# A change to a kernel

A Trainium2 kernel in raw Bass. Each change is traced through the code before it is run; then its result is given, and at the end why.

## The inputs

From the reference program:

~~~python
D_MODEL = 1024
BATCH = 1
SEQ = 1024
DEPTH = 2
DEC_BATCH = 8
DEC_SEQ = 8
PAST_LEN = 2048
PAGE_SIZE = 128
N_EVEN = (DEPTH + 1) // 2
N_ODD = DEPTH // 2
HEAD_DIM = 64
NSA_HEADS = 8
NSA_KV_HEADS = 2
NSA_GROUP = NSA_HEADS // NSA_KV_HEADS
CMP_BLOCK = 64
SEL_BLOCK = CMP_BLOCK
CMP_HIDDEN = 64
SEL_TOPK = 16
NSA_WINDOW = 512
SEL_FORCE = 1.0e4
SSM_HEADS = 8
SSM_HEAD_DIM = 64
SSM_D_INNER = SSM_HEADS * SSM_HEAD_DIM
SSM_GROUPS = 2
SSM_STATE = 128
SSM_CONV = 4
SSM_CHUNK = 128
SSM_CONV_DIM = SSM_D_INNER + 2 * SSM_GROUPS * SSM_STATE
SWA_HEADS = 16
SWA_KV_HEADS = 2
SWA_GROUP = SWA_HEADS // SWA_KV_HEADS
SWA_WINDOW = 128
FFN_HIDDEN = -(-8 * D_MODEL // (3 * 256)) * 256
Q_BLK = 128
RMS_EPS = 1e-6
NSA_WIDTH = NSA_HEADS * HEAD_DIM
NSA_KV_WIDTH = 2 * NSA_KV_HEADS * HEAD_DIM
EVEN_SPLITS = (NSA_WIDTH, NSA_KV_WIDTH, NSA_KV_WIDTH, NSA_KV_WIDTH, 3 * NSA_HEADS, SSM_D_INNER, SSM_CONV_DIM, SSM_HEADS)
EVEN_PROJ = sum(EVEN_SPLITS)
F32 = jnp.float32
~~~

The reference program's inputs, by name, type and shape:

~~~text
x_prompt: float32 [1, 1024, 1024]
x_sample: float32 [8, 8, 1024]
cache_nsa_cmp_kv: float32 [1, 160, 128, 2, 2, 64]
cache_nsa_slc_kv: float32 [1, 160, 128, 2, 2, 64]
state_nsa_win_kv: float32 [1, 8, 512, 2, 2, 64]
state_ssm: float32 [1, 8, 8, 64, 128]
state_ssm_conv: float32 [1, 8, 3, 1024]
state_swa_kv: float32 [1, 8, 128, 2, 2, 64]
page_table: int32 [8, 16]
norm_mix: float32 [2, 1024]
norm_ffn: float32 [2, 1024]
norm_final: float32 [1024]
w_in_even: float32 [1, 1024, 2848]
w_out_even: float32 [1, 1024, 1024]
cmp_pe_k: float32 [1, 64, 64]
cmp_w1_k: float32 [1, 64, 64, 64]
cmp_w2_k: float32 [1, 64, 64]
cmp_pe_v: float32 [1, 64, 64]
cmp_w1_v: float32 [1, 64, 64, 64]
cmp_w2_v: float32 [1, 64, 64]
ssm_conv_w: float32 [1, 4, 1024]
ssm_conv_b: float32 [1, 1024]
ssm_dt_bias: float32 [1, 8]
ssm_a_log: float32 [1, 8]
ssm_d: float32 [1, 8]
ssm_norm: float32 [1, 512]
w_in_odd: float32 [1, 1024, 1280]
w_out_odd: float32 [1, 1024, 1024]
swa_sinks: float32 [1, 16]
w_gate_up: float32 [2, 1024, 5632]
w_down: float32 [2, 2816, 1024]
~~~

## The kernel

This version passes the check below. Parts that the changes do not touch are left out, as marked.

~~~python
from contextlib import ExitStack
import numpy as np
import concourse.bass as bass
from concourse import mybir
F32 = mybir.dt.float32
F32R = mybir.dt.float32r
I32 = mybir.dt.int32
ALU = mybir.AluOpType
ACT = mybir.ActivationFunctionType
AX_X = mybir.AxisListType.X
P = 128
HALF = 64
D_MODEL = 1024
KC = D_MODEL // P
SEQ = 1024
NB = 8
DL = 8
TS = NB * DL
T = SEQ + TS
PT = SEQ // P
NT = PT + 1
# ... lines 22 to 26 left out
G = 2
# ... lines 28 to 35 left out
SH = 8
# ... lines 37 to 54 left out
WCOL = 256
# ... lines 56 to 142 left out
        self.engine, self.sem, self.n = engine, sem, 0
# ... lines 144 to 147 left out
def build(nc, d, const):
    ctx = ExitStack()
    with ctx:
# ... lines 151 to 153 left out
        def sem(name):
            if name not in sems:
                sems[name] = ctx.enter_context(nc.semaphore(name))
            return sems[name]
# ... lines 158 to 174 left out
        def at(start, *shape, parts=P):
            size = int(np.prod(shape))
            v = arena[0:parts, start:start + size]
            if len(shape) == 2:
                v = v.rearrange("p (a b) -> p a b", a=shape[0])
            if len(shape) == 3:
                v = v.rearrange("p (a b c) -> p a b c", a=shape[0], b=shape[1])
            if len(shape) == 4:
                v = v.rearrange("p (a b c e) -> p a b c e", a=shape[0], b=shape[1], c=shape[2])
            return v
        xT = at(x0, KC, T)
        hT = at(h0, KC, T)
        kv2 = 4096
# ... lines 188 to 203 left out
        ident = sb("ident", [P, P])
        ones = sb("ones", [P, P])
        cols = sb("cols", [P, 84])
        row40 = sb("row40", [1, 40])
# ... lines 208 to 212 left out
        rtok = sb("rtok", [P, NT])
# ... lines 214 to 216 left out
        gd = sb("gd", [P, NT, 32])
        gates = gd[:, :, 0:24]
        sinks = sb("sinks", [P, R1, G])
        sink_col = sb("sink_col", [P, 1])
# ... lines 221 to 225 left out
        ps = ctx.enter_context(nc.psum_tensor("ps", [P, 8, 512], F32))
# ... lines 227 to 243 left out
        for m in range(1, 3):
            c = COL_KV + m * WCOL
            panels.append(lambda w, c=c: [(w[:, :, :], w_in0[:, :, c:c + WCOL])])
        for m in range(4):
            c = COL_X + m * WCOL
            panels.append(lambda w, c=c: [(w[:, :, :], w_in0[:, :, c:c + WCOL])])
        def query_panel(src, heads, rp):
            def pieces(w):
                out = []
                for r in range(2):
                    for g in range(G):
                        c = (g * heads + 2 * rp + r) * HD
                        out.append((w[:, :, r * P + g * HD:r * P + g * HD + HD], src[:, :, c:c + HD]))
# ... lines 257 to 260 left out
        for m in range(2):
            c = COL_Z + m * WCOL
            panels.append(lambda w, c=c: [(w[:, :, :], w_in0[:, :, c:c + WCOL])])
        PROJ0 = len(panels)
        dense = []
        def out_panel0(m):
            src = d["w_out_even"][0]
            def pieces(w):
                n = slice(m * WCOL, (m + 1) * WCOL)
                out = [(w[g * HD:(g + 1) * HD, 0:R0, :],
                        src[g * 256:(g + 1) * 256, n].rearrange("(r e) n -> e r n", e=HD)) for g in range(G)]
                return out + [(w[:, R0:, :], src[512:1024, n].rearrange("(c p) n -> p c n", p=P))]
            return pieces
        def out_panel1(m):
            src = d["w_out_odd"][0]
            def pieces(w):
                n = slice(m * WCOL, (m + 1) * WCOL)
                return [(w[g * HD:(g + 1) * HD, :, :],
                         src[g * 512:(g + 1) * 512, n].rearrange("(r e) n -> e r n", e=HD)) for g in range(G)]
            return pieces
        def down_cols(f, e):
            return KC * WCOL // (e - f)
        def ffn_panels(l):
            for kind, f, e in FSTEPS:
# ... lines 285 to 289 left out
                for c in range(0, D_MODEL, n):
# ... lines 291 to 303 left out
        w_kv0 = at(w0 - 256, KC, WCOL + 32)
# ... lines 305 to 352 left out
        LANDED = 32
        ROWS = (1 + PT + 80, 48)
        xg = [at(o, m + SHIFT, 256) for o, m in zip((kv0, kv0 + 2176), ROWS)]
# ... lines 356 to 362 stand in the diff
        conv_out = at(3072, 1, 1024, parts=(NB + 1) * XPAD)[:, 0]
        rows84 = at(40192, 1, P, parts=84)[:, 0]
        sinkx = at(40320, 1, P, parts=1)[:, 0]
# ... lines 366 to 369 left out
        pe_hid = cst[:, 712:714]
# ... lines 371 to 375 left out
        adt = cst[:, 624:624 + NT * SH].rearrange("p (i h) -> p i h", h=SH)
# ... lines 377 to 385 left out
        m_de = [small[:, 8 * k:8 * k + 8] for k in range(2)]
        m_all = [small[:, 16 + 8 * k:24 + 8 * k] for k in range(2)]
        s0_in = at(z0, NB, 4, SN)
# ... lines 389 to 401 stand in the diff
            "w2_in": [(w2[0:HD, 0], d["cmp_w2_k"][0]), (w2[HD:, 0], d["cmp_w2_k"][0]),
                      (w2[0:HD, 1], d["cmp_w2_v"][0]), (w2[HD:, 1], d["cmp_w2_v"][0])],
            "pe_in": [(xg[0][b * BLK:(b + 1) * BLK, 1 + PT, kv * P + g * HD:kv * P + (g + 1) * HD], d[n][0])
# ... lines 405 to 413 left out
        def load(e, name, after=None):
            if after:
                e.wait_ge(stage_end, END[after])
            for dst, src in loads[name]:
                e.dma_start(dst, src).then_inc(sem(name), 16)
        def loaded(e, name):
            e.wait_ge(sem(name), 16 * len(loads[name]))
        stores = [0]
        def store(e, dst, src):
            stores[0] += 1
            e.dma_start(dst, src).then_inc(stored, 16)
        def rows(x):
            return x.rearrange("t a g e -> t (a g e)")
        def tile_n(i):
            return P if i < PT else TS
        def toks(i):
            return slice(i * P, i * P + tile_n(i))
        rs_flat = rstd[:].rearrange("p a b -> p (a b)")[:, 0:T]
        PIECES = [("kv", m, i) for m in range(3) for i in range(NT)]
        for kind, units in (("x", XC), ("q", R0), ("z", R0)):
            PIECES += [(kind, u, j) for u in range(units) for j in range(len(SPLIT))]
        FIRST = {kind: [p[0] for p in PIECES].index(kind) for kind in ("kv", "x", "q", "z")}
        def piece_bank(p):
            return 4 + p % 4 if p < FIRST["q"] else 6 + p % 2
        def by_act(p):
            kind, _, i = PIECES[p]
            return kind in "xqz" or kind == "kv" and i % 2 == 0
        def evictions(p):
            return sum(by_act(o) == by_act(p) for o in range(p + 1))
# ... lines 443 to 451 stand in the diff
            e.wait_ge(sem(f"front_{engine}"), FRONT_STEPS[engine].index(name) + 1)
        def x_loaded(e, i):
            e.wait_ge(sem(f"x_in{(i + 1) // 2}"), 16 if i == 0 else 32)
        class Pieces:
# ... lines 456 to 460 left out
            def one(self):
# ... lines 462 to 467 left out
                if before:
                    piece_evicted(pe, before[-1])
                out = ps[:, piece_bank(p)]
                for k in range(KC):
                    if kind == "kv":
                        n = WCOL if u else WCOL + 32
                        mm = nc.tensor.matmul(out[0:tile_n(i), 0:n], hT[:, k, toks(i)], self.w[:, k, 0:n],
                                              start=k == 0, stop=k == KC - 1)
                    else:
                        a, b = SPLIT[i]
                        mm = nc.tensor.matmul(out[:, 0:b - a], self.w[:, k, u % 2 * P:(u % 2 + 1) * P], hT[:, k, a:b],
                                              start=k == 0, stop=k == KC - 1)
                mm.then_inc(sem("piece"), 1)
                if kind in "xqz" and u % 2 == 1 and i == len(SPLIT) - 1 or kind == "kv" and i == NT - 1:
                    self.E.free_panel(sem("piece"), p + 1)
# ... lines 483 to 488 stand in the diff
                    self.n += 1
                    if by_act(p) != self.act:
                        continue
                    self.e.wait_ge(sem("piece"), p + 1)
                    done = sem("piece_out_act" if self.act else "piece_out_dve")
                    copy = nc.scalar.copy if self.act else nc.vector.tensor_copy
                    src = ps[:, piece_bank(p)]
                    if kind in "xqz":
                        a, b = SPLIT[i]
                        src = src[:, 0:b - a]
# ... lines 499 to 507 stand in the diff
                        copy(zT[:, u, a:b], src).then_inc(done, 1)
                    elif b > SEQ:
                        copy(xbc[:, u, XPAD + a:XPAD + SEQ], src[:, 0:SEQ - a])
                        copy(tail[:, u, :, XPAD:], src[:, SEQ - a:].rearrange("p (b t) -> p b t", b=NB)).then_inc(done, 1)
                    else:
                        copy(xbc[:, u, XPAD + a:XPAD + b], src).then_inc(done, 1)
        def front_pe(pe, E):
            loaded(pe, "ident_in")
            piece = Pieces(pe, E)
# ... lines 517 to 557 stand in the diff
                hidden_pe(pe, q)
            loaded(pe, "conv_in")
            for c in range(XC):
                nc.tensor.transpose(ps[:, 2, c * 24:(c + 1) * 24], conv_in[:, c * P:(c + 1) * P], ident[0:24, 0:24])
            step_wait(pe, "dve", "adt")
            nc.tensor.matmul(ps[:, 2, 192:192 + PT * SH], causal, adt[:, 0:PT].rearrange("p i h -> p (i h)"),
# ... lines 564 to 569 stand in the diff
            piece(4)
            values_pe(pe, 0)
            piece(5)
            step_wait(pe, "dve", "blocks0")
# ... lines 574 to 581 left out
            step_wait(pe, "dve", "packed")
            for c in range(XC):
                mm = nc.tensor.transpose(ps[0:27, 4 + c // 4, (c % 4) * P:(c % 4 + 1) * P], conv_pack[:, c], ident[:])
            mm.then_inc(sem("front_pe"), 1)
            step_wait(pe, "dve", "blocks1")
# ... lines 587 to 607 left out
        def keys_pe(pe, batch):
            m = ROWS[batch]
            step_wait(pe, "act", f"hidden{batch}")
# ... lines 611 to 616 left out
            mm.then_inc(sem("front_pe"), 1)
        def values_pe(pe, batch):
            first, last = BATCH[batch]
            step_wait(pe, "dve", f"keys{batch}")
            for s in range((last - first) // NPAGE):
                mm = nc.tensor.transpose(ps[0:NCB, 2 + s // 4, (s % 4) * P:(s % 4 + 1) * P],
                                         vcT[batch][:, s * NCB:(s + 1) * NCB], ident[:])
            mm.then_inc(sem("front_pe"), 1)
        def front_dve(dve, E):
            v, ch = nc.vector, E.chain
# ... lines 627 to 673 stand in the diff
            v.tensor_copy(dtok[:, 0:PT, 8:16], ps[:, 2, 192:192 + PT * SH].rearrange("p (i h) -> p i h", h=SH))
            v.tensor_copy(dtok[0:TS, PT, 8:16], ps[0:TS, 2, 256:256 + SH])
            v.memset(xbc[:, :, 0:XPAD], 0.0)
            v.tensor_copy(tail[:, :, :, 0:XPAD], ps[:, 2, 0:192].rearrange("p (c b k) -> p c b k", c=XC, b=NB))\
                .then_inc(sem("front_dve"), 1)
# ... lines 679 to 686 left out
            step_wait(dve, "pe", "conv_out_tr")
            for h in range(2):
                i = v.tensor_copy(conv_out[:, h * 512:(h + 1) * 512], ps[0:27, 4 + h])
            i.then_inc(sem("front_dve"), 1)
            ssm_dve(dve, E)
        def softplus_dve(dve, E):
# ... lines 693 to 695 left out
            ch(v.tensor_tensor(x, gd[:, :, 24:32], dt_bias.unsqueeze(1).to_broadcast([P, NT, SH]), ALU.add))
            ch(v.tensor_scalar(e, x, -1.0, None, ALU.mult))
            v.tensor_tensor(e, e, x, ALU.max).then_inc(sem("front_dve"), 1)
            v.tensor_scalar(dt, x, 0.0, None, ALU.max)
            step_wait(dve, "act", "exp_dt")
            ch(v.tensor_scalar(e2, e, 2.0, None, ALU.add))
            ch(v.reciprocal(e2, e2))
# ... lines 703 to 709 left out
            v.scalar_tensor_tensor(out=adt, in0=dt, scalar=-1.0, in1=a_exp.unsqueeze(1).to_broadcast([P, NT, SH]),
                                   op0=ALU.mult, op1=ALU.mult).then_inc(sem("front_dve"), 1)
        def conv_parts(c):
            for part in range(2):
                out = acc[c % 2][:, 0:SEQ] if part == 0 else acc[c % 2][:, SEQ:].rearrange("p (b t) -> p b t", b=NB)
                taps = [xbc[:, c, k:k + SEQ] if part == 0 else tail[:, c, :, k:k + DL] for k in range(CONV)]
                yield out, taps
        def taps_dve(dve, E, c):
            v = nc.vector
            dve.wait_ge(sem("conv_first"), c + 1)
            v.tensor_copy(conv_pack[:, c, 0:XPAD], xbc[:, c, SEQ:SEQ + XPAD])
            i = v.tensor_copy(conv_pack[:, c, XPAD:27].rearrange("p (b k) -> p b k", b=NB), tail[:, c, :, DL:DL + XPAD])
            if c == XC - 1:
                i.then_inc(sem("front_dve"), 1)
            for k in range(1, CONV):
                w = cols[:, CONV_W + k * XC + c:CONV_W + k * XC + c + 1]
# ... lines 726 to 730 left out
        def keys_dve(dve, E, batch):
            v = nc.vector
            m, (first, last) = ROWS[batch], BATCH[batch]
            step_wait(dve, "pe", f"w2{batch}")
# ... lines 735 to 737 left out
            if batch == 0:
                v.tensor_copy(kcp.rearrange("p (n b) -> p n b", b=2), got[:, 0, 1:1 + PT])
                for b in range(2):
                    v.tensor_copy(vcp.rearrange("p (h n b) -> p h n b", h=8, b=2)[:, :, :, b],
                                  got[:, 1, 1:1 + PT, 1 - b].unsqueeze(1).to_broadcast([P, 8, PT]))
            for b in range(2):
                i = v.tensor_copy(vcT[batch].rearrange("p (n b) -> p n b", b=2)[:, :, b], got[:, 1, r:r + n, 1 - b])
            i.then_inc(sem("front_dve"), 1)
        def values_dve(dve, E, batch):
            s0, s1 = BATCH[batch][0] // NPAGE, BATCH[batch][1] // NPAGE
            step_wait(dve, "pe", f"values{batch}")
            for k, s in enumerate(range(s0, s1, 4)):
                e = min(s + 4, s1)
# ... lines 751 to 756 stand in the diff
            nc.scalar.activation(small[:, 63:64], eps_c[:], ACT.Sqrt)
            evict = Evict(act, True)
            def root(i):
                n = tile_n(i)
                x_loaded(act, i)
                E.chain(nc.scalar.activation(sq_junk[0:n], xin[i][0:n], ACT.Square, accum_out=rtok[0:n, i:i + 1]))
# ... lines 763 to 781 stand in the diff
            for p in range(NT, FIRST["x"]):
                evict()
                if p == 2 * NT - 4:
                    loaded(act, "table_in")
# ... lines 786 to 792 left out
            piece_evicted(act, NT - 2)
# ... lines 794 to 796 left out
            step_wait(act, "dve", "tails")
            for c in range(XC):
                evict(3)
                piece_evicted(act, FIRST["x"] + 3 * c + 2)
                for out, taps in conv_parts(c):
                    i = nc.scalar.activation(out, taps[0], ACT.Identity, scale=cols[:, CONV_W + c:CONV_W + c + 1],
                                             bias=cols[:, CONV_B + c:CONV_B + c + 1])
# ... lines 804 to 813 left out
        def hidden_act(act, batch):
            act.wait_ge(sem("w1_used"), (batch + 1) * W1_CHUNKS)
            step_wait(act, "dve", "pe_hid")
            for kv in range(2):
                i = nc.scalar.activation(hid[batch][:, kv], ps[:, kv, 0:2 * ROWS[batch]], ACT.Gelu_apprx_tanh,
                                         bias=pe_hid[:, kv:kv + 1])
# ... lines 820 to 822 left out
        def lay_rows(E, dst, src):
            E.chain(nc.gpsimd.tensor_copy(by_element(dst), src.rearrange("p i (k g e) -> p (i k) g e", k=2, g=G)))
# ... lines 825 to 831 left out
            for i in range(p, p + n, SHIFT):
                lay_rows(E, page_rows(batch, i, SHIFT), page_rows(batch, i + SHIFT, SHIFT))
        def front_pool(pool, E):
# ... lines 835 to 842 stand in the diff
            pool.dma_start(rows(d["cmp_prompt"][0, 0]).rearrange("(i p) n -> p i n", p=P), cmp_raw)\
                .then_inc(sem("conv_stored"), 16)
            pool.dma_start(d["cmp_sample"][0].rearrange("b t a g e -> (b t) (a g e)"), cmp_new).then_inc(sem("conv_stored"), 16)
# ... lines 846 to 858 left out
            piece_evicted(pool, 3 * NT - 1)
            piece_evicted(pool, 3 * NT - 2)
            store(pool, rows(d["slc_prompt"][0, 0]).rearrange("(i p) n -> p i n", p=P), kvt[:, 0:PT, 0:256])
            store(pool, d["slc_sample"][0].rearrange("b t a g e -> (b t) (a g e)"), kvt[0:TS, PT, 0:256])
            store(pool, rows(d["win_prompt"][0, 0]).rearrange("(i p) n -> p i n", p=P), kvt[:, 4:PT, 256:512])
            for b in range(NB):
                store(pool, rows(d["win_sample"][0, b])[WIN0 - DL:], kvt[b * DL:(b + 1) * DL, PT, 256:512])
# ... lines 866 to 875 left out
            step_wait(pool, "dve", "conv_out")
# ... lines 877 to 907 left out
        def front_sp(sp, weights):
            load(sp, "ident_in")
            for i in range(NT):
                src = d["x_prompt"][0, i * P:(i + 1) * P] if i < PT else d["x_sample"].rearrange("b t n -> (b t) n")
                sp.dma_start(xin[i][0:tile_n(i)], src).then_inc(sem(f"x_in{(i + 1) // 2}"), 16)
                if i == 2:
                    weights(1)
            loaded(sp, "table_in")
# ... lines 916 to 922 stand in the diff
            cache_pages(sp, 0, 42, 53)
            cache_pages(sp, 0, 64, 72)
            weights(SLOTS + 2)
# ... lines 926 to 931 left out
            load(sp, "ssm_state_in")
            load(sp, "cmp_bias_in")
            weights(PROJ0)
            sp.wait_ge(sem("piece"), len(PIECES))
            load(sp, "bias_in")
        def order_of(c):
            return 0 if c == PT else c + 1
        def ssm_pe(pe, E, piece):
            def before(c):
                n, t, k = tile_n(c), toks(c), order_of(c)
# ... lines 942 to 944 left out
                for j in range(4):
                    nc.tensor.transpose(ps[0:n, 0, j * P:(j + 1) * P], xc[:, j, t], ident[:])
                for g in range(G):
                    nc.tensor.transpose(ps[0:n, 1, g * P:(g + 1) * P], xc[:, 4 + g, t], ident[:])
                    nc.tensor.matmul(ps[0:n, 1, 256 + g * P:256 + g * P + n], xc[:, 4 + g, t], xc[:, 6 + g, t],
                                     start=True, stop=True)
                if c == PT:
                    nc.tensor.matmul(ps[0:TS, 1, 320:328], last_tok, dtok[0:TS, PT, 8:16], start=True, stop=True)
                    for h in range(SH):
                        j = h // 2
                        nc.tensor.matmul(ps[h % 2 * HD:(h % 2 + 1) * HD, 1, 448 + 8 * j:456 + 8 * j],
                                         adt[0:TS, PT, h:h + 1].to_broadcast([TS, HD]), own_seq, start=True, stop=True)
                for h in range(SH):
                    mm = nc.tensor.matmul(ps[:, 2 + h // 4, (h % 4) * n:(h % 4 + 1) * n],
                                          adt[0:n, c, h:h + 1].to_broadcast([n, P]), causal if c < PT else causal8,
# ... lines 960 to 964 left out
            step_wait(pe, "dve", "conv_out")
            loaded(pe, "ssm_state_in")
# ... lines 967 to 969 left out
            for b in range(NB + 1):
                if b < NB:
                    for j in range(4):
                        mm = nc.tensor.transpose(ps[:, 4 * (1 - b % 2), j * P:(j + 1) * P], s0_in[:, b, j], ident[:])
# ... lines 974 to 985 left out
            step_wait(pe, "dve", "own_rows")
# ... lines 987 to 1019 left out
            for j in range(4):
                mm = nc.tensor.transpose(ps[:, 4, j * P:(j + 1) * P], m_st[:, 2 * j:2 * j + 2], ident[:])
            mm.then_inc(sem("front_pe"), 1)
        def scores_pe(pe):
            for p in range(FIRST["z"] - 2, FIRST["z"]):
                piece_evicted(pe, p)
            for i in range(PT):
                for r in range(R0):
                    for g in range(G):
                        o = (i * R0 + r) * PCB
                        half = slice(g * HD, (g + 1) * HD)
                        mm = nc.tensor.matmul(ps[:, 6 + g, o:o + PCB], qT[half, r, toks(i)], kcp[half], start=True, stop=True)
            mm.then_inc(sem("front_pe"), 1)
            step_wait(pe, "dve", "kc_added")
        def ssm_dve(dve, E):
# ... lines 1035 to 1089 left out
            i.then_inc(sem("front_dve"), 1)
# ... lines 1091 to 1109 left out
            step_wait(dve, "pe", "final_tr")
            v.tensor_copy(s0t, ps[:, 4]).then_inc(sem("front_dve"), 1)
        def scores_dve(dve):
            loaded(dve, "cmp_bias_in")
            dve.wait_ge(sem("conv_stored"), 64)
            step_wait(dve, "pe", "kc_scores")
# ... lines 1116 to 1118 left out
            i.then_inc(sem("front_dve"), 1)
        def scores_max_dve(dve, E):
            v, ch = nc.vector, E.chain
            step_wait(dve, "dve", "kc_added")
# ... lines 1123 to 1125 left out
            v.tensor_tensor(s3, s3, cm.unsqueeze(2).to_broadcast([P, 64, PCB]), ALU.subtract).then_inc(sem("front_dve"), 1)
        def scores_p_dve(dve, E):
            v, ch = nc.vector, E.chain
            s3 = sc.rearrange("p i (h n) -> p (i h) n", n=PCB)
            step_wait(dve, "act", "kc_exp")
# ... lines 1131 to 1137 left out
            v.tensor_tensor(s3, s3, cden.unsqueeze(2).to_broadcast([P, 64, PCB]), ALU.mult).then_inc(sem("front_dve"), 1)
        def ssm_act(act, E, evict):
# ... lines 1140 to 1155 left out
            for b in range(NB):
# ... lines 1157 to 1159 left out
                nc.scalar.copy(s0t, ps[:, 4 * (1 - b % 2)]).then_inc(sem("s0t_ready"), 1)
# ... lines 1161 to 1163 left out
            for c in range(PT):
# ... lines 1165 to 1167 left out
                if c == 3:
                    step_wait(act, "dve", "kc_max")
# ... lines 1170 to 1174 left out
        def ssm_pool(pool, E):
# ... lines 1176 to 1179 left out
            step_wait(pool, "dve", "final")
# ... lines 1181 to 1234 left out
        def window_load(e, b):
            src = d["state_nsa_win_kv"][0, b].rearrange("(j p) a g e -> p j a (g e)", p=P)
            for h, dst in enumerate((win_k[b], win_v[b])):
                e.dma_start(dst, src[:, :, h]).then_inc(sem(f"win_in{SEQ_SLOT[b]}"), 16)
        def attn_pe(pe, E):
            step_wait(pe, "dve", "final")
# ... lines 1241 to 1250 left out
            step_wait(pe, "dve", "kc_p")
            for i in range(PT):
                mm = nc.tensor.transpose(ps[:, 6 + i // 4, (i % 4) * P:(i % 4 + 1) * P], sc[:, i], ident[:])
            mm.then_inc(sem("front_pe"), 1)
# ... lines 1255 to 1282 left out
            def compressed(ri):
                r, i, _ = UNITS[2 * ri]
                if ri == 0:
                    step_wait(pe, "dve", "pc")
# ... lines 1287 to 1340 left out
        def attn_dve(dve, E):
# ... lines 1342 to 1346 left out
            step_wait(dve, "pe", "turned")
            for k in range(2):
                i = v.tensor_copy(pcT[:, 4 * k:4 * k + 4], ps[:, 6 + k].rearrange("p (i t) -> p i t", i=4))
            i.then_inc(sem("front_dve"), 1)
# ... lines 1351 to 1416 left out
        def attn_act(act, E):
            act.wait_ge(sem("kt_tr"), 2)
            nc.scalar.copy(kW, ps[:, 3:6].rearrange("p b c -> p (b c)")[:, 0:T]).then_inc(sem("kt_w"), 1)
# ... lines 1420 to 1429 left out
            def base(ri):
                r, i, _ = UNITS[2 * ri]
                act.wait_ge(sem("at_cmp"), ri + 1)
                nc.scalar.copy(oN[:, r, toks(i)], ps[:, 6 + ri % 2, 256:384]).then_inc(sem("at_base"), 1)
            def factors(ri):
# ... lines 1435 to 1437 left out
                nc.scalar.copy(fac[ri % 2], ps[:, 6 + ri % 2, 2 * P:4 * P]).then_inc(sem("at_fac"), 1)
# ... lines 1439 to 1518 left out
        def dec_sp(sp):
            step_wait(sp, "pe", "turned")
# ... lines 1521 to 1562 left out
        def dec_pe(pe, E):
# ... lines 1564 to 1574 left out
            done = [0]
# ... lines 1576 to 1582 left out
            def turn_keys(b, j):
# ... lines 1584 to 1588 left out
                for i in range(4):
                    src = page_k[b][:, 4 * j + i] if j < 4 else win_k[b][:, i]
# ... lines 1591 to 1608 left out
            def values(bp):
                pe.wait_ge(sem("dt_e"), bp + 1)
                for j in range(6):
                    bank = group("p", bp, j)
                    if j < 5:
                        for i in range(4):
                            src = ds[:, 8 * j + 2 * i:8 * j + 2 * i + 2].rearrange("p a b -> p (a b)") if j < 4 \
# ... lines 1616 to 1645 left out
            def turn_out(bp):
                pe.wait_ge(sem("dt_ob"), bp + 1)
                bank = group("o", bp, 0)
                nc.tensor.transpose(bank[:, 0:P], ob_dec[bp % 2], ident[:]).then_inc(sem("dt_tr"), 1)
# ... lines 1650 to 1709 left out
        def dec_act(act, E):
# ... lines 1711 to 1737 left out
            nc.scalar.activation(rs_flat, rs_flat, ACT.Exp, scale=-0.5).then_inc(sem("dt_ce"), 1)
# ... lines 1739 to 1773 left out
        def dec_dve(dve, E):
# ... lines 1775 to 1789 left out
            v.tensor_tensor(pc, pc, m4.unsqueeze(2).to_broadcast([P, 4, NCB]), ALU.subtract).then_inc(sem("dt_dve"), 1)
# ... lines 1791 to 1795 left out
            v.tensor_tensor(pc, pc, d4.unsqueeze(2).to_broadcast([P, 4, NCB]), ALU.mult).then_inc(sem("dt_dve"), 1)
# ... lines 1797 to 1813 left out
            v.tensor_tensor(sel_bd, imp.unsqueeze(1).to_broadcast([P, 4, NCB]),
                            pair_own.unsqueeze(2).to_broadcast([P, 4, NCB]), ALU.mult).then_inc(sem("dt_dve"), 1)
# ... lines 1816 to 1826 left out
            for bp in range(NB // 2):
# ... lines 1828 to 1830 left out
                if bp == NPAIR - 1:
                    dve.wait_ge(sem("dt_pv"), 2)
                    v.tensor_tensor(last_bias.rearrange("p a (b c) -> p a b c", c=BLK),
                                    dec_off.unsqueeze(1).unsqueeze(1).to_broadcast([P, NCB // 2, 2, BLK]),
                                    selb[:, bp, 0:NCB].rearrange("p (a b) -> p a b", b=2).unsqueeze(3)
                                    .to_broadcast([P, NCB // 2, 2, BLK]), ALU.add).then_inc(sem("dt_bias"), 1)
# ... lines 1837 to 1906 left out
        def split_unit(pe, E, s, n, w_of, x_of, before=None):
# ... lines 1908 to 1917 left out
        def lead_pair(pe, E, w_of, x_of, before, between=None, first=None):
# ... lines 1919 to 1976 left out
        def sums_act(act, E):
            act.wait_ge(sem("sums"), E.after("sums", 2) + 1)
            E.chain(nc.scalar.activation(rs_flat[:, 0:SEQ], ps[:, 6:8].rearrange("p b c -> p (b c)"), ACT.Ln,
                                         scale=1.0 / D_MODEL, bias=eps_c[:]))
            nc.scalar.activation(rs_flat[:, 0:SEQ], rs_flat[:, 0:SEQ], ACT.Exp, scale=-0.5).then_inc(sem("rs_done"), 1)
            act.wait_ge(sem("sums"), E.count["sums"])
            E.chain(nc.scalar.activation(rs_flat[:, SEQ:], ps[:, 6, 0:TS], ACT.Ln, scale=1.0 / D_MODEL, bias=eps_c[:]))
            nc.scalar.activation(rs_flat[:, SEQ:], rs_flat[:, SEQ:], ACT.Exp, scale=-0.5).then_inc(sem("rs_done"), 1)
        def token_sums_act(act, E):
# ... lines 1986 to 1989 left out
            nc.scalar.activation(rtok[0:TS, PT:], rtok[0:TS, PT:], ACT.Exp, scale=-0.5).then_inc(sem("rtok_done"), 1)
        def residual_act(act, E, g0):
            for u in range(KC):
                act.wait_ge(sem("x_new"), E.after("x_new") + 1)
                g = cols[:, g0 + u:g0 + u + 1]
                nc.scalar.activation(h_hi[u], xT[:, u], ACT.Copy, scale=g).then_inc(sem("h_hi"), 1)
# ... lines 1996 to 2050 left out
        def cast_out(act, l, p):
            k = OUT_ORDER[l][p]
            act.wait_ge(sem("o_hi"), l * KC + p)
            nc.scalar.copy(o_hi[l][k], o_of[l](k)).then_inc(sem("o_hi"), 1)
# ... lines 2055 to 2099 left out
        def ffn_act(act, E):
            sums_act(act, E)
            for kind, k, _ in FSTEPS:
                if kind == "up":
# ... lines 2104 to 2106 left out
                    nc.scalar.copy(a_hi[k % FG], a_raw[k % FG]).then_inc(sem("hidden_hi"), 1)
# ... lines 2108 to 2169 left out
        def proj1_act(act, E):
# ... lines 2171 to 2179 left out
            nc.scalar.copy(kT1[:, 0:SEQ], ps[:, 6:8].rearrange("p b c -> p (b c)")).then_inc(sem("kt1"), 1)
            act.wait_ge(sem("kt1_tr"), 2)
            nc.scalar.copy(kT1[:, SEQ:], ps[:, 6, 0:TS]).then_inc(sem("kt1"), 1)
        def proj1_dve(dve, E):
# ... lines 2184 to 2186 left out
            for kind, r in Q_UNITS:
# ... lines 2188 to 2195 left out
                for i in range(1, NT, 2):
                    E.unit_wait(1)
                    v.tensor_scalar(kvt1[:, i], ps[:, 3, 0:WCOL], rtok[:, i:i + 1], None, ALU.mult).then_inc(unit_free[1], 1)
# ... lines 2199 to 2317 left out
        def swa_copy(e, copy, u, ii):
# ... lines 2319 to 2321 left out
            src = ps[:, 4 + ii].rearrange("p (k t) -> p k t", k=4)
            dst = pt1[u % 2][:, 4 * ii:4 * ii + 4]
            if U1[u][1] == 0 and ii == 0:
                src, dst = src[:, 1::2], dst[:, 1::2]
            copy(dst, src).then_inc(sem(f"sw_copied{ii}"), 1)
        def swa_dve(dve, E):
# ... lines 2328 to 2335 left out
            for n in range(N1 + 4):
# ... lines 2337 to 2340 left out
                if u is not None:
                    after_attn(dve, "exp", u + 1)
                    dn = den6[u % 6]
                    v.reciprocal(dn, dn).then_inc(sem("at_s"), 1)
                if n == SAMPLE_SUM:
# ... lines 2346 to 2349 left out
                    v.reciprocal(dn, dn).then_inc(sem("sd_dve"), 1)
# ... lines 2351 to 2375 left out
        def sample_dve(dve, E, kind, from8, bank):
# ... lines 2377 to 2388 left out
            else:
                for g in range(G):
                    half = slice(g * HD, (g + 1) * HD)
                    src = from8[half].rearrange("p b (g r t) -> p b g r t", g=G, r=R1)
                    for b4 in range(2):
                        dst = oT1[half, :, SEQ + 32 * b4:SEQ + 32 * (b4 + 1)].rearrange("p r (b t) -> p b r t", b=4)
                        i = v.tensor_copy(dst, src[:, 4 * b4:4 * b4 + 4, g])
            i.then_inc(sem("sw_scored"), 1)
            if kind == "new":
# ... lines 2398 to 2401 left out
                v.tensor_scalar(es, m, -1.0, sink_col[:], ALU.mult, ALU.add).then_inc(sem("sd_dve"), 1)
        def swa_act(act, E):
            for n in range(N1 + 4):
# ... lines 2405 to 2408 left out
                if u is not None:
# ... lines 2410 to 2412 left out
                    nc.scalar.copy(fac1[u % 2], ps[:, 6 + u % 2, 256:512]).then_inc(sem("at_oT"), 1)
# ... lines 2414 to 2591 left out
        def store_sp(sp):
            for i in range(NT):
                sp.wait_ge(sem("y_half0"), i + 1)
                sp.wait_ge(sem("y_half1"), i + 1)
                dst = d["y_prompt"][0, toks(i)] if i < PT else d["y_sample"].rearrange("b t n -> (b t) n")
                sp.dma_start(dst, yo[i][0:tile_n(i)]).then_inc(sem("y_stored"), 16)
# ... lines 2598 to 2660 left out
        def _(sp):
            sent = [0]
            def weights(upto):
                while sent[0] < upto:
# ... lines 2665 to 2667 left out
                    for dst, src in panels[n](wp[n % SLOTS] if n else w_kv0):
                        sp.dma_start(dst, src).then_inc(w_ready[n % SLOTS], 16)
                    sent[0] += 1
            dense_sent = [0]
            def dense_weights(upto):
                while dense_sent[0] < upto:
# ... lines 2674 to 2678 left out
                    for dst, src in dense[n](w):
                        sp.dma_start(dst, src).then_inc(sem("w_end") if last else wd_ready[n % WSLOTS], 16)
# ... lines 2681 to 2722 left out
~~~

## The check

Each version is built for the chip and then run in the instruction-level simulator with its race detector on. The run must end, and the outputs must be finite and agree with the reference within bounds. A version can fail by a data race, a semaphore race, a deadlock, NaN or inf, wrong values, a read of memory that it has not written, or a refusal by the build. The simulator fills memory that was never written with NaN and refuses most reads of bytes that still belong to an earlier tile.

## Change 1, to the kernel above

~~~diff
--- before.py
+++ after.py
@@ -356,7 +356,6 @@
         cmp_raw = at(0, PT, 256)
         xraw = at(31488, KC, T)
         xin = [at(i * D_MODEL if i < 4 else 26368 + (i - 4) * D_MODEL, D_MODEL, 1)[:, :, 0] for i in range(NT)]
-        xn = [at(kv2 + k * D_MODEL, D_MODEL, 1)[:, :, 0] for k in range(2)]
         sq_junk = at(kv2 + 2 * D_MODEL, D_MODEL, 1)[:, :, 0]
         w1c = [at(s * 2 * EQ * HD, 2, EQ, HD) for s in range(W1SLOTS)]
         conv_in = blocks[0:NB * XPAD, NB * NCB:]
@@ -389,13 +388,13 @@
         m_bd = [at(kv0 + g * 1024, NB, SN, parts=TS) for g in range(G)]
         free_b = b0 + R0 * T
         loads = {
-            "setup_in": [(rows84[0:16], d["norm_mix"].rearrange("l (c p) -> (l c) p", p=P)),
+            "gains_in": [(rows84[0:16], d["norm_mix"].rearrange("l (c p) -> (l c) p", p=P)),
                          (rows84[16:32], d["norm_ffn"].rearrange("l (c p) -> (l c) p", p=P)),
                          (rows84[32:40], d["norm_final"].rearrange("(c p) -> c p", p=P)),
                          (rows84[40:44], d["ssm_norm"][0].rearrange("(c p) -> c p", p=P)),
                          (rows84[44:76], d["ssm_conv_w"][0].rearrange("k (c p) -> (k c) p", p=P)),
-                         (rows84[76:84], d["ssm_conv_b"][0].rearrange("(c p) -> c p", p=P)),
-                         (row40[0:1, 0:16], d["swa_sinks"]), (row40[0:1, 16:24], d["ssm_d"]),
+                         (rows84[76:84], d["ssm_conv_b"][0].rearrange("(c p) -> c p", p=P))],
+            "setup_in": [(row40[0:1, 0:16], d["swa_sinks"]), (row40[0:1, 16:24], d["ssm_d"]),
                          (row40[0:1, 24:32], d["ssm_dt_bias"]), (row40[0:1, 32:40], d["ssm_a_log"])],
             "ident_in": [(ident[:], const["ident"])],
             "table_in": [(table[:], d["page_table"].rearrange("b n -> (b n)").rearrange("(a n) -> a n", a=1))],
@@ -443,9 +442,9 @@
         def piece_evicted(e, p):
             e.wait_ge(sem("piece_out_act" if by_act(p) else "piece_out_dve"), evictions(p))
         FRONT_STEPS = {
-            "pe": ["rows", "sink_row", "conv_tail", "w20", "values0", "w21", "values1", "conv_out_tr", "kc_scores", "final_tr",
+            "pe": ["gains", "sink_row", "norm_rows", "conv_tail", "w20", "values0", "w21", "values1", "conv_out_tr", "kc_scores", "final_tr",
                    "turned"],
-            "dve": ["ones", "sink_in", "cols", "abs_dt", "adt", "pe_hid", "tails", "keys0", "blocks0", "packed",
+            "dve": ["ones", "cols", "sink_in", "a_log", "abs_dt", "adt", "h_normed", "pe_hid", "tails", "keys0", "blocks0", "packed",
                     "keys1", "blocks1", "conv_out", "own_rows", "kc_added", "kc_max", "kc_p", "final", "pc"],
             "act": ["exp_dt", "hidden0", "hidden1", "kc_exp"]}
         def step_wait(e, engine, name):
@@ -483,6 +482,10 @@
         class Evict:
             def __init__(self, e, act):
                 self.e, self.act, self.n = e, act, 0
+            def normed(self, dst, src, factor):
+                if self.act:
+                    return nc.scalar.activation(dst, src, ACT.Copy, scale=factor)
+                return nc.vector.tensor_scalar(dst, src, factor, None, ALU.mult)
             def __call__(self, count=1):
                 for _ in range(count):
                     p, (kind, u, i) = self.n, PIECES[self.n]
@@ -499,9 +502,10 @@
                     if kind == "kv":
                         n = tile_n(i)
                         dst = kvt[0:n, i, (u - 1) * 256:u * 256] if u else cmp_raw[:, i] if i < PT else cmp_new
+                        self.e.wait_ge(sem("rtok_inv"), i + 1)
                         if u == 0:
-                            copy(gd[0:n, i], src[0:n, WCOL:WCOL + 32])
-                        copy(dst, src[0:n, 0:WCOL]).then_inc(done, 1)
+                            self.normed(gd[0:n, i], src[0:n, WCOL:WCOL + 32], rtok[0:n, i:i + 1])
+                        self.normed(dst, src[0:n, 0:WCOL], rtok[0:n, i:i + 1]).then_inc(done, 1)
                     elif kind == "q":
                         nc.scalar.mul(qT[:, u, a:b], src, HD ** -0.5).then_inc(done, 1)
                     elif kind == "z":
@@ -517,41 +521,36 @@
             def raw_pe(i):
                 n = tile_n(i)
                 x_loaded(pe, i)
-                if i:
-                    pe.wait_ge(sem("x_raw"), i)
+                if i >= 2:
+                    pe.wait_ge(sem("x_raw"), 2 * (i - 1))
+                    pe.wait_ge(sem("h_tile"), 2 * (i - 1))
                 for c in range(KC):
-                    mm = nc.tensor.transpose(ps[:, 2 + c // 4, (c % 4) * n:(c % 4 + 1) * n],
+                    mm = nc.tensor.transpose(ps[:, 2 * (i % 2) + c // 4, (c % 4) * n:(c % 4 + 1) * n],
                                              xin[i][0:n, c * P:(c + 1) * P], ident[0:n, 0:n])
                 mm.then_inc(sem("raw_tr"), 1)
-            def normed_pe(i):
-                n = tile_n(i)
-                pe.wait_ge(sem("x_normed"), i + 1)
-                if i:
-                    pe.wait_ge(sem("h_tile"), i)
-                for c in range(KC):
-                    mm = nc.tensor.transpose(ps[:, c // 4, (c % 4) * n:(c % 4 + 1) * n],
-                                             xn[i % 2][0:n, c * P:(c + 1) * P], ident[0:n, 0:n])
-                mm.then_inc(sem("normed_tr"), 1)
-            for step in range(NT + 2):
-                if step == 1:
-                    normed_pe(0)
+            for step in range(NT + 1):
                 if step < NT:
                     raw_pe(step)
-                if 2 <= step <= NT:
-                    normed_pe(step - 1)
+                if step == 0:
+                    loaded(pe, "gains_in")
+                    nc.tensor.transpose(ps[:, 7, 0:84], rows84, ident[0:84, 0:84]).then_inc(sem("front_pe"), 1)
                 if step == 1:
                     loaded(pe, "setup_in")
                     step_wait(pe, "dve", "ones")
-                    nc.tensor.transpose(ps[:, 6, 0:84], rows84, ident[0:84, 0:84])
-                    nc.tensor.matmul(ps[:, 6, 128:168], ones[0:1, :], row40[0:1, :], start=True, stop=True)\
+                    nc.tensor.matmul(ps[:, 6, 128:168], ones[0:1, :], row40[0:1, :], start=True, stop=True)
+                    step_wait(pe, "dve", "sink_in")
+                    nc.tensor.matmul(ps[:, 6, 256:257], sinkx, ones[0:1, 0:1], start=True, stop=True)\
                         .then_inc(sem("front_pe"), 1)
-                    step_wait(pe, "dve", "sink_in")
-                    nc.tensor.matmul(ps[:, 7, 0:1], sinkx, ones[0:1, 0:1], start=True, stop=True)\
-                        .then_inc(sem("front_pe"), 1)
-                if step >= 2:
-                    pe.wait_ge(sem("h_tile"), step - 1)
+                if step:
+                    pe.wait_ge(sem("h_tile"), 2 * step)
                     piece()
             piece(FIRST["x"] - NT)
+            piece_evicted(pe, FIRST["x"] - 4)
+            for i in range(NT):
+                n = tile_n(i)
+                mm = nc.tensor.transpose(ps[:, (2, 3, 7)[i // 4], (i % 4) * P:(i % 4) * P + n],
+                                         rtok[0:n, i:i + 1].to_broadcast([n, P]), ident[0:n, 0:n])
+            mm.then_inc(sem("front_pe"), 1)
             loaded(pe, "front_in")
             pe.wait_ge(sem("rows_laid"), 1)
             for q in range(W1_CHUNKS):
@@ -564,6 +563,7 @@
                              start=True, stop=True)
             nc.tensor.matmul(ps[0:TS, 2, 256:256 + SH], causal8, adt[0:TS, PT], start=True, stop=True)\
                 .then_inc(sem("front_pe"), 1)
+            step_wait(pe, "dve", "h_normed")
             piece(4)
             step_wait(pe, "dve", "tails")
             keys_pe(pe, 0)
@@ -627,47 +627,56 @@
             v.memset(eps_c[:], EPS)
             v.memset(ones[:], 1.0).then_inc(sem("front_dve"), 1)
             v.memset(gd[:, PT], 0.0)
-            def setup():
+            def gains():
+                step_wait(dve, "pe", "gains")
+                v.tensor_copy(cols[:], ps[:, 7, 0:84]).then_inc(sem("front_dve"), 1)
+                step_wait(dve, "dve", "cols")
+            def sinks_in():
                 loaded(dve, "setup_in")
                 v.tensor_copy(sinkx.rearrange("p (h t) -> p h t", t=DL),
                               row40[0:1, 0:16].unsqueeze(2).to_broadcast([1, 16, DL])).then_inc(sem("front_dve"), 1)
+            def setup():
                 step_wait(dve, "pe", "sink_row")
-                v.tensor_copy(cols[:], ps[:, 6, 0:84])
                 v.tensor_scalar(sinks[:], ps[:, 6, 128:144].rearrange("p (g r) -> p r g", g=G), -1.0, None, ALU.mult)
                 for h2 in range(2):
                     half = slice(h2 * HD, (h2 + 1) * HD)
                     v.tensor_copy(d_col[half, :], ps[half, 6, 144 + h2:152:2])
                 v.tensor_copy(dt_bias, ps[:, 6, 152:160])
                 v.tensor_copy(a_exp, ps[:, 6, 160:168])
-                ch(v.tensor_copy(sink_col[:], ps[:, 7, 0:1]))
+                ch(v.tensor_copy(sink_col[:], ps[:, 6, 256:257]))
                 dve.sem_inc(sem("front_dve"), 1)
             evict = Evict(dve, False)
-            for step in range(NT + 2):
+            for step in range(NT + 1):
+                if step == 0:
+                    gains()
                 if step < NT:
                     i, n = step, tile_n(step)
-                    dve.wait_ge(sem("rtok"), i + 1)
-                    if i >= 2:
-                        dve.wait_ge(sem("normed_tr"), i - 1)
-                    ch(v.reciprocal(rtok[0:n, i:i + 1], rtok[0:n, i:i + 1]))
-                    v.tensor_scalar(xn[i % 2][0:n], xin[i][0:n], rtok[0:n, i:i + 1], None, ALU.mult)\
-                        .then_inc(sem("x_normed"), 1)
-                if step == 0:
-                    setup()
-                if 1 <= step <= NT:
-                    i, n = step - 1, tile_n(step - 1)
-                    dve.wait_ge(sem("normed_tr"), i + 1)
-                    for h in range(2):
+                    dve.wait_ge(sem("raw_tr"), i + 1)
+                    for h in (1, 0):
+                        if h == 0:
+                            dve.wait_ge(sem("x_raw"), 2 * i + 1)
                         g = cols[:, gain("mix") + 4 * h:gain("mix") + 4 * h + 4]
                         mm = v.tensor_tensor(hT[:, 4 * h:4 * h + 4, toks(i)],
-                                             ps[:, h, 0:4 * n].rearrange("p (c t) -> p c t", c=4),
+                                             ps[:, 2 * (i % 2) + h, 0:4 * n].rearrange("p (c t) -> p c t", c=4),
                                              g.unsqueeze(2).to_broadcast([P, 4, n]), ALU.mult)
-                    mm.then_inc(sem("h_tile"), 1)
-                if step >= 2:
+                        mm.then_inc(sem("h_tile"), 1)
+                    if i == 0:
+                        sinks_in()
+                    dve.wait_ge(sem("rtok"), i + 1)
+                    v.reciprocal(rtok[0:n, i:i + 1], rtok[0:n, i:i + 1]).then_inc(sem("rtok_inv"), 1)
+                    if i == 0:
+                        setup()
+                if step:
                     evict()
             piece_evicted(dve, NT - 1)
             piece_evicted(dve, NT - 2)
             softplus_dve(dve, E)
             evict(FIRST["x"] - NT)
+            step_wait(dve, "pe", "norm_rows")
+            for k in range(KC):
+                v.tensor_tensor(hT[:, k, 0:SEQ], hT[:, k, 0:SEQ], ps[:, 2:4].rearrange("p b c -> p (b c)"), ALU.mult)
+                i = v.tensor_tensor(hT[:, k, SEQ:], hT[:, k, SEQ:], ps[:, 7, 0:TS], ALU.mult)
+            i.then_inc(sem("front_dve"), 1)
             dve.wait_ge(sem("w1_used"), W1_CHUNKS)
             v.tensor_copy(pe_hid, ps[:, 0:2, 0]).then_inc(sem("front_dve"), 1)
             step_wait(dve, "pe", "conv_tail")
@@ -751,6 +760,7 @@
                 i = nc.vector.tensor_copy(vc[:, s:e, :], ps[0:NCB, 2 + k, 0:(e - s) * P].rearrange("p (b c) -> p b c", b=e - s))
             i.then_inc(sem("front_dve"), 1)
         def front_act(act, E):
+            load(act, "gains_in")
             load(act, "table_in")
             load(act, "setup_in")
             step_wait(act, "dve", "ones")
@@ -763,19 +773,21 @@
                 nc.scalar.activation(rtok[0:n, i:i + 1], rtok[0:n, i:i + 1], ACT.Sqrt, scale=1.0 / D_MODEL, bias=eps_c[0:n])\
                     .then_inc(sem("rtok"), 1)
             root(0)
-            for step in range(NT + 2):
+            for step in range(NT + 1):
                 if step < NT:
                     i, n = step, tile_n(step)
                     act.wait_ge(sem("raw_tr"), i + 1)
                     for h in range(2):
-                        mm = nc.scalar.copy(xraw[:, 4 * h:4 * h + 4, toks(i)],
-                                            ps[:, 2 + h, 0:4 * n].rearrange("p (c t) -> p c t", c=4))
-                    mm.then_inc(sem("x_raw"), 1)
+                        if h:
+                            act.wait_ge(sem("h_tile"), 2 * i + 1)
+                        nc.scalar.copy(xraw[:, 4 * h:4 * h + 4, toks(i)],
+                                       ps[:, 2 * (i % 2) + h, 0:4 * n].rearrange("p (c t) -> p c t", c=4))\
+                            .then_inc(sem("x_raw"), 1)
                 if step + 1 < NT:
                     root(step + 1)
-                if step >= 2:
+                if step:
                     evict()
-            step_wait(act, "dve", "cols")
+            step_wait(act, "dve", "a_log")
             nc.scalar.activation(a_exp, a_exp, ACT.Exp)
             step_wait(act, "dve", "abs_dt")
             nc.scalar.activation(soft[1], soft[1], ACT.Exp, scale=-1.0).then_inc(sem("front_act"), 1)
@@ -835,8 +847,7 @@
             load(pool, "front_in")
             load(pool, "conv_in")
             loaded(pool, "front_in")
-            pool.wait_ge(sem("normed_tr"), NT)
-            pool.wait_ge(sem("x_raw"), NT)
+            pool.wait_ge(sem("x_raw"), 2 * NT)
             pool.dma_start(d["x_spill"], xraw.rearrange("p c t -> p (c t)")).then_inc(sem("x_spilled"), 16)
             piece_evicted(pool, NT - 1)
             piece_evicted(pool, NT - 2)
@@ -916,7 +927,8 @@
             cache_pages(sp, 0, 0, 8)
             weights(2)
             cache_pages(sp, 0, 8, 22)
-            sp.wait_ge(sem("normed_tr"), NT)
+            sp.wait_ge(sem("raw_tr"), NT)
+            sp.wait_ge(sem("rtok"), NT)
             cache_pages(sp, 0, 22, 42)
             weights(SLOTS)
             sp.wait_ge(sem("x_spilled"), 16)
~~~

### Trace

Step 1. The hunks, in order.
- The two `xn` buffers at `kv2` go.
- `setup_in` splits: the six `rows84` loads become `gains_in`.
- `FRONT_STEPS` is renumbered. pe: gains 1, sink_row 2, norm_rows 3, conv_tail 4. dve: ones 1, cols 2, sink_in 3, a_log 4, abs_dt 5, adt 6, h_normed 7, pe_hid 8, tails 9.
- `Evict.normed` scales kv evictions by `rtok`, behind a new wait on `rtok_inv`.
- `front_pe`: raw transposes alternate banks 0,1 and 2,3; rows84 goes to bank 7, sinks to bank 6; `rtok` is broadcast and transposed into banks 2, 3, 7; a wait for `h_normed` comes before `piece(4)`.
- `front_dve`: hT comes from the raw transposes times gain, and is multiplied by the norm rows later.
- `front_act`: the gains load, the half-by-half handshake, and `a_log`.
- Pool and SP swap their `normed_tr` waits.

Step 2. Numbering of the steps. PE increments `front_pe` at the rows84 transpose (1), the sinkx matmul (2), the last norm transpose (3) and the causal8 matmul (4). DVE increments at ones, the cols copy, the sinkx copy, `dve.sem_inc`, abs_dt, adt, the last hT multiply and pe_hid. Both match the lists.

Step 3. Can the raw loop collide in a bank? Tile 0: PE fills banks 0 and 1, `raw_tr` = 1. ACT copies bank 0, giving `x_raw` = 1; DVE starts with h = 1 on bank 1, giving `h_tile` = 1. ACT then waits for `h_tile` >= 1 and reads bank 1; DVE waits for `x_raw` >= 1 and reads bank 0. The two readers never share a bank. Tile 2 reuses banks 0 and 1 after `x_raw` >= 2 and `h_tile` >= 2, which is tile 0 complete. Tile 8 waits for 14 and 14, which is tile 6 complete. No collision.

Step 4. Does the start deadlock? DVE `gains()` needs only PE's rows84 transpose at step 0, behind `raw_pe(0)` and `gains_in`, which ACT issues first. `sinks_in()` precedes the `rtok` wait. `setup()` waits for sink_row at PE step 1, whose `raw_pe(1)` has no x_raw wait. PE then needs ones and sink_in, both already given. At step 5 piece 4 needs piece 0 evicted; ACT did that at its step 1, after `rtok_inv` >= 1. ACT issues `root(step + 1)` before its evict, so `rtok` for the next tile does not hang on that step's piece. At step 9 PE waits for `h_tile` >= 18, exactly 2 * 9 increments. The loop drains.

Step 5. Banks 6 and 7 early on. Piece 2 is first in bank 6, at PE step 3 behind `h_tile` >= 6. DVE read the sinks from bank 6 in `setup()` at i = 0, earlier on its in-order queue. Piece 3 meets bank 7 at step 4; the cols copy precedes every `h_tile`. The second bank 6 matmul has start=True on column 256; the Trainium skill's PSUM page says that clears bits, not data, so columns 128:168 stand.

Step 6. Arena overlap: `cmp_raw` at 0 to 2048 lies over xin[0] and xin[1]. Eviction of piece 1 by DVE writes 256 to 512, inside xin[0]. Its readers are PE's transposes, finished before piece 1, and ACT's Square, covered by `rtok` >= 1, which DVE waited for. Piece 4 writes inside xin[1], read long before. SP now waits for `raw_tr` >= 9 and `rtok` >= 9, which covers the two remaining readers of xin and the writes of sq_junk. The exact cache page addresses are left out.

Step 7. Operands. `ACT.Copy` with a [n,1] scale already appears in `residual_act`. The DVE tensor_tensor forms have one PSUM input each. The transpose input [n,128] broadcast gives [128,n]: tiles 0 to 3 fill bank 2, 4 to 7 bank 3, tile 8 puts 64 columns in bank 7. Shapes fit `ps[:, 2:4]` as 1024 and `ps[:, 7, 0:TS]`.

Step 8. May PE write banks 2, 3, 7 there? `piece_evicted(pe, 23)` is the last kv piece in bank 7 (24, 25, 26 go to 4, 5, 6). Bank 3's last raw reader is ACT on tile 7; PE piece 12 needed ACT's eviction of piece 8, later on ACT's queue, so that read is over. Piece 21 needed piece 17's eviction, which waited for `rtok_inv` >= 9, so rtok is final. The entry is ordered.

Step 9. Who holds banks 2, 3 and 7 until DVE has read them? DVE reads them in `v.tensor_tensor(hT[:, k, 0:SEQ], hT[:, k, 0:SEQ], ps[:, 2:4]...)`, eight times, and signals h_normed (7) only after the last. After norm_rows PE runs `loaded(pe, "front_in")`, `rows_laid`, the `hidden_pe(pe, q)` chunks, `loaded(pe, "conv_in")`, then
`nc.tensor.transpose(ps[:, 2, c * 24:(c + 1) * 24], conv_in...)`,
a write of bank 2 columns 0 to 192. Then `step_wait(pe, "dve", "adt")` asks for 6 and the matmuls write columns 192 to 264. Only after those comes `step_wait(pe, "dve", "h_normed")`. Bank 7 is safe, since piece 27 follows that wait and the bank is untouched in between; bank 2 is not.

Step 10. Could something else order the bank 2 pair? adt is signalled by `softplus_dve`, before DVE evicts pieces 9 to 26 and before the multiplies. Between norm_rows and its wait for `w1_used` >= W1_CHUNKS, DVE signals only h_normed. The body of `hidden_pe` is left out, but the diff does not touch it, and a DVE signal later than h_normed needs every chunk used first, so the chunks cannot wait for pe_hid. `rows_laid` comes from Pool, whose printed waits are on evictions, none of which follows the multiplies. The DVE wait on `w1_used` comes after its multiplies and holds back only DVE. The reverse order is not possible either: no wait makes DVE's read precede the transposes. The W1 chunks may take long enough that the numbers usually come out right, but that is duration, not a semaphore.

Step 11. What the overlap means: a PE write against a VectorE read on bank 2 in all quadrants. The PSUM page calls this pairing a collision even at different columns; and if the transposes land first, tokens 0 to 191 are scaled by conv state rather than 1/rms.

Step 12. Remaining places. The hT rewrite follows every kv matmul through norm_rows, and x pieces start behind h_normed. `a_log` covers `a_exp`. Pool's spill waits for `x_raw` >= 18, all copies. These close.

Step 13. Weighing: the handshake, numbering, aliasing and start-up hold. One fault stands: the conv_tail writes of bank 2 are not ordered after the h_normed reads of bank 2, on any schedule. With the race detector on, the forecast is a data race there, met before any wrong value would be compared.

Verdict before the run: it fails with a data race (chance of passing: 6 in 100).

### Result

The version failed with a data race.

~~~text
PsumBankConflict: PSUM bank conflict (core 0): PE WRITE(ps) and the earlier DVE READ(ps) both use PSUM bank 2, partitions 0-31, and nothing orders them: the earlier instruction is DVE instruction #87 and engine PE is only synchronized with DVE instructions through #71.
Prior Instruction I-20526 : DVE TensorTensor out=[dt.float32@arena_set+16320:[[48304, 128], [1, 1024]]] in=[dt.float32@arena_set+16320:[[48304, 128], [1, 1024]], dt.float32@ps_set+1024:[[4096, 128], [1, 1024]]] op=AluOpType.mult 
Current Instruction I-679 :  PE Matmult wait:S[conv_in]>=16 out=[dt.float32@ps_set+1024:[[4096, 128], [1, 24]]] in=[dt.float32@ident_set:[[128, 24], [1, 24]], dt.float32@blocks_set+256:[[1280, 24], [1, 128]]] start_tensor_calc=True stop_tensor_calc=True is_transpose=True tile_size=(32, 128) tile_position=(0, 0) 
~~~

## Trying a fix

Step 9 found this pair: I-20526 is a DVE multiply reading `ps[:, 2:4]`, and I-679 is a `conv_in` transpose writing 24 columns of bank 2. The repair must move PE's existing `h_normed` wait ahead of those transposes, which also leaves piece 27 covered.

~~~diff
--- before.py
+++ after.py
@@ -557,4 +557,5 @@
                 hidden_pe(pe, q)
             loaded(pe, "conv_in")
+            step_wait(pe, "dve", "h_normed")
             for c in range(XC):
                 nc.tensor.transpose(ps[:, 2, c * 24:(c + 1) * 24], conv_in[:, c * P:(c + 1) * P], ident[0:24, 0:24])
@@ -564,5 +565,4 @@
             nc.tensor.matmul(ps[0:TS, 2, 256:256 + SH], causal8, adt[0:TS, PT], start=True, stop=True)\
                 .then_inc(sem("front_pe"), 1)
-            step_wait(pe, "dve", "h_normed")
             piece(4)
             step_wait(pe, "dve", "tails")
~~~

`h_normed` follows the last multiply, so the transposes and both matmuls into bank 2 come after every DVE read of it. The new risk is a deadlock, but before that signal DVE needs only `norm_rows` and pieces up to 26, all issued earlier by PE; its `w1_used` wait comes afterwards. The count 7 is unchanged. A later fault, hidden until now in left-out lines that reuse the old `xn` space, remains possible, so a pass is likely but not certain. Chance of passing: 84 in 100.

The patched version passed the check.

The run confirms that moving the existing wait cures the fault: the wait loses no count, and nothing of the change is undone; on a chip it was not run. It gives up the overlap of the bank 2 writes with the multiplies and leaves the `adt` wait redundant. The forecast's "needs only" is false: `softplus_dve` also waits for ACT's `exp_dt`, whose printed DVE waits, `a_log` and `abs_dt`, are signalled earlier. Some lines of `softplus_dve` are left out, so the print alone does not exclude a further wait there; the run, which ended, shows that none deadlocks.

## Why change 1 failed

The deciding rule is that a TensorE write and a VectorE access of one PSUM bank and quadrant must be ordered, whatever the columns; the Trainium skill's PSUM page states it. Before the change, DVE took hT from banks 0 and 1, and bank 2's last reader before `conv_tail` was ACT's raw copy, followed on ACT's queue by evictions that PE awaited. A chip could be harmed: overlap raises `PSUM_COLLISION` and spoils reads.

The trace in hindsight. The verdict was right; step 9 decided it by placing the conv transposes before the `h_normed` wait. Two phrases of step 10 are false. "printed waits are on evictions": Pool also waits for `front_in`, for `x_raw` at 18 and, further on, for DVE's `conv_out`, which DVE signals after the multiplies. "The reverse order is not possible either": the message lists the DVE read as the earlier instruction, so that order is possible, merely not enforced. Step 10 also rests on the left-out `hidden_pe` and the unprinted `rows_laid` increment, and guesses at the chunks' duration; the message settles the ordering doubt. Step 9's bank 7 claim leans on `hidden_pe` too. The patched version passed with the entry of step 8 unchanged.

To carry over. When a change parks new data in a PSUM bank for another engine to read, and an engine other than the reader next writes the same bank and quadrants, as here, check that a wait, direct or through other engines, puts that write after the read; a wait later on the writer's queue does not.
